# A change to a kernel

A Trainium2 kernel in Tile. Each change is traced through the code before it is run; then its result is given, and at the end why.

## The inputs

From the reference program:

~~~python
D_MODEL = 1024
BATCH = 1
SEQ = 1024
DEPTH = 2
CHUNK = 64
Q_BLOCK = 128
N_EVEN = (DEPTH + 1) // 2
N_ODD = DEPTH // 2
MLA_HEADS = 8
MLA_Q_LORA = 384
MLA_KV_LORA = 256
MLA_NOPE = 64
MLA_ROPE = 32
MLA_V = 64
SB_HEADS = 8
SB_HEAD_DIM = 64
SB_W = SB_HEADS * SB_HEAD_DIM
AB_WIDTH = MLA_HEADS * MLA_V + SB_W
AB_IN = MLA_Q_LORA + MLA_KV_LORA + MLA_ROPE + 3 * SB_W + AB_WIDTH
DIFF_HEADS = 8
DIFF_HEAD_DIM = 64
DIFF_QK = DIFF_HEADS * 2 * DIFF_HEAD_DIM
DIFF_WIDTH = DIFF_HEADS * 2 * DIFF_HEAD_DIM
DIFF_IN = 2 * DIFF_QK + 2 * DIFF_WIDTH
REL_BUCKETS = 32
REL_MAX_DIST = 128
ROPE_THETA = 10000.0
NORM_EPS = 1e-6
SUBLN_EPS = 1e-5
NEG_INF = -1e30
kernel_name = 'hybrid_mla_stickbreak_diffattn_encoder'
_drawn_inputs = setup_inputs
def setup_inputs(seed: int = 0) -> dict:
    key = jax.random.key(seed)
    ks = jax.random.split(key, 24)
    nrm = lambda k, shape, s: jax.random.normal(k, shape, jnp.float32) * s
    D = D_MODEL
    return {
        'x': nrm(ks[0], (BATCH, SEQ, D), 1.0),
        'c': nrm(ks[1], (BATCH, D), 1.0),
        'pos_offset': (jax.random.randint(ks[2], (BATCH,), 0, 64) * CHUNK).astype(jnp.int32),
        'rel_bias_table': nrm(ks[3], (REL_BUCKETS, DIFF_HEADS), 0.5),
        'ada_w': nrm(ks[4], (DEPTH, D, 3 * D), D ** -0.5),
        'ada_b': nrm(ks[5], (DEPTH, 3 * D), 0.01),
        'norm_g': 1.0 + nrm(ks[6], (DEPTH, D), 0.01),
        'final_g': 1.0 + nrm(ks[7], (D,), 0.01),
        'ab_w_in': nrm(ks[8], (N_EVEN, D, AB_IN), D ** -0.5),
        'ab_q_norm_g': 1.0 + nrm(ks[9], (N_EVEN, MLA_Q_LORA), 0.01),
        'ab_kv_norm_g': 1.0 + nrm(ks[10], (N_EVEN, MLA_KV_LORA), 0.01),
        'ab_w_uq': nrm(ks[11], (N_EVEN, MLA_Q_LORA, MLA_HEADS * (MLA_NOPE + MLA_ROPE)), MLA_Q_LORA ** -0.5),
        'ab_w_ukv': nrm(ks[12], (N_EVEN, MLA_KV_LORA, MLA_HEADS * (MLA_NOPE + MLA_V)), MLA_KV_LORA ** -0.5),
        'ab_w_out': nrm(ks[13], (N_EVEN, AB_WIDTH, D), AB_WIDTH ** -0.5),
        'dif_w_in': nrm(ks[14], (N_ODD, D, DIFF_IN), D ** -0.5),
        'dif_lam_q1': nrm(ks[15], (N_ODD, DIFF_HEAD_DIM), 0.1),
        'dif_lam_k1': nrm(ks[16], (N_ODD, DIFF_HEAD_DIM), 0.1),
        'dif_lam_q2': nrm(ks[17], (N_ODD, DIFF_HEAD_DIM), 0.1),
        'dif_lam_k2': nrm(ks[18], (N_ODD, DIFF_HEAD_DIM), 0.1),
        'dif_subln_g': 1.0 + nrm(ks[19], (N_ODD, 2 * DIFF_HEAD_DIM), 0.01),
        'dif_w_out': nrm(ks[20], (N_ODD, DIFF_WIDTH, D), DIFF_WIDTH ** -0.5),
    }
def setup_inputs(seed=0):
    import zlib
    import numpy as np
    out = dict(_drawn_inputs(seed))
    spreads = {}
    factors = {'ada_b': 4.59,
     'norm_g': 8.0,
     'final_g': 34.347,
     'ab_q_norm_g': 8.0,
     'ab_kv_norm_g': 8.0,
     'dif_lam_q1': 4.693,
     'dif_lam_k1': 6.304,
     'dif_lam_q2': 4.985,
     'dif_lam_k2': 8.0,
     'dif_subln_g': 64.0,
     'rel_bias_table': 3.043}
    for name, (base, spread) in spreads.items():
        noise = np.random.default_rng([zlib.crc32(name.encode()), seed]).standard_normal(out[name].shape)
        drawn = base * np.exp(spread * noise) if base else spread * noise
        out[name] = __import__('jax').numpy.asarray(drawn.astype(out[name].dtype))
    for name, factor in factors.items():
        out[name] = (out[name] * factor).astype(out[name].dtype)
    return out
~~~

## The kernel

This version passes the check below. Parts that the changes do not touch are left out, as marked.

~~~python
import math
from contextlib import ExitStack
import numpy as np
import concourse.bass as bass
import concourse.tile as tile
from concourse import mybir
from concourse.masks import make_identity
from concourse._compat import with_exitstack
F32 = mybir.dt.float32
F32R = mybir.dt.float32r
BF16 = mybir.dt.bfloat16
I32 = mybir.dt.int32
AF = mybir.ActivationFunctionType
ALU = mybir.AluOpType
AX = mybir.AxisListType
PSUM = bass.MemoryType.PSUM
DRAM = bass.MemoryType.DRAM
P = 128
D = 1024
S = 1024
KC = D // P
NT = S // P
NB_AB = 22
NEG = -1e30
ORDER = (4, 0, 5, 1, 6, 2, 7, 3)
LAM_INIT = 0.8 - 0.6 * math.exp(-0.3)
NREL = 1152
NZB = 4
VB0 = 2
EH = "pool"
EL = "pool"
N_FILL = (3, 3, 3, 3, 2, 2, 4, 4)
QB1 = 3
N_AHEAD = ((0, "vs", 1), (1, "zt", 2), (4, "w_st", 2), (5, "w_st", 2))
SC = "avavavvv"
LOK = lambda k, g: k in (0, 7)
WLO = ("vec", "pool")
PT1 = 3
ZB1 = 2
INV_FREQ = (
# ... lines 41 to 45 left out
BUCKET_STARTS = (
# ... lines 47 to 51 left out
def _two_pi_parts():
    rest = 2.0 * math.pi
    parts = []
    for _ in range(3):
        m, e = math.frexp(rest)
        part = math.ldexp(math.floor(m * 1024.0) / 1024.0, e)
        parts.append(part)
        rest -= part
    parts.append(rest)
    return parts
@with_exitstack
def kernel_body(ctx, tc, a, out):
    nc = tc.nc
    mm = nc.tensor.matmul
    def dma(dst, src):
        dst = dst.bitcast(F32) if dst.dtype == F32R else dst
        src = src.bitcast(F32) if src.dtype == F32R else src
        return nc.sync.dma_start(dst, src)
    const = ctx.enter_context(tc.tile_pool(name="const", bufs=1))
    wpool = ctx.enter_context(tc.tile_pool(name="wpool", bufs=2))
    rpool = ctx.enter_context(tc.tile_pool(name="rpool", bufs=16))
    dram = ctx.enter_context(tc.tile_pool(name="dram", bufs=1, space=DRAM))
    ps_s = ctx.enter_context(tc.tile_pool(name="ps_s", bufs=3, space=PSUM))
    ps_t = ctx.enter_context(tc.tile_pool(name="ps_t", bufs=2, space=PSUM))
    ps_v = ctx.enter_context(tc.tile_pool(name="ps_v", bufs=1, space=PSUM))
    ps_d = ctx.enter_context(tc.tile_pool(name="ps_d", bufs=2, space=PSUM))
    def res(name, dt=F32R):
        return rpool.tile([P, S], dt, name=name, tag="res")
    def s_bank():
        return ps_s.tile([P, 512], F32, name="sc", tag="sc")
    def t_bank():
        return ps_t.tile([P, 512], F32, name="tr", tag="tr")
    def v_bank():
        return ps_v.tile([P, 512], F32, name="pv", tag="pv")
    def d_bank():
        return ps_d.tile([P, 512], F32, name="psd", tag="psd")
    zs_d = dram.tile([4, P, S], F32, name="zs_d")
    yh_d = [dram.tile([8, P, S], F32, name=f"yh{i}_d") for i in range(2)]
    yl_d = [dram.tile([8, P, S], F32, name=f"yl{i}_d") for i in range(2)]
    cqh_d = dram.tile([3, P, S], F32, name="cqh_d")
    cql_d = dram.tile([3, P, S], F32, name="cql_d")
    ckh_d = dram.tile([2, P, S], F32, name="ckh_d")
    ckl_d = dram.tile([2, P, S], F32, name="ckl_d")
    tq_d = dram.tile([2, P, S], F32, name="tq_d")
    rq_d = dram.tile([NT, P], F32, name="rq_d")
    rkv_d = dram.tile([NT, P], F32, name="rkv_d")
    krot_d = dram.tile([P, S], F32, name="krot_d")
    xp_d = dram.tile([S, D], F32, name="xp_d")
    x1_d = dram.tile([S, D], F32, name="x1_d")
    rel_r = dram.tile([8, NREL], F32, name="rel_r")
    rel_d = dram.tile([8, 24, NREL], F32, name="rel_d")
    rin_d = dram.tile([8, NT, P], F32, name="rin_d")
    rst_d = dram.tile([8, NT, P], F32, name="rst_d")
    gate_d = dram.tile([2, D], F32, name="gate_d")
    smalls = const.tile([P, 82], F32, name="smalls")
# ... lines 107 to 109 left out
    identf = const.tile([P, P], F32, name="identf")
    make_identity(nc, identf)
    identb = const.tile([P, P], BF16, name="identb")
    make_identity(nc, identb)
    ones_sq = const.tile([P, P], F32, name="ones_sq")
    nc.gpsimd.memset(ones_sq, 1.0)
    ones = ones_sq[:, 0:1]
    mask_sb = const.tile([P, P], BF16, name="mask_sb")
# ... lines 118 to 120 left out
    mask_ch = const.tile([P, P], BF16, name="mask_ch")
    nc.gpsimd.memset(mask_ch, 0.0)
    nc.gpsimd.memset(mask_ch[0:64, 64:128], NEG)
    modc = [const.tile([P, 16], F32, name=f"modc{i}") for i in range(2)]
    gsc = [const.tile([P, 8], F32, name=f"gsc{i}") for i in range(2)]
    c_act = const.tile([P, 8], F32, name="c_act")
    neglam = const.tile([P, 1], F32, name="neglam")
    subgl = const.tile([P, 1], F32, name="subgl")
    def sub(eng, out_, x_, y_):
        return (nc.vector if eng == "vec" else nc.gpsimd).tensor_tensor(out_, x_, y_, op=ALU.subtract)
    def split(hi, lo, src, eng_hi="act", eng_lo="vec"):
        if eng_hi == "act":
            nc.scalar.copy(hi, src)
        else:
            (nc.vector if eng_hi == "vec" else nc.gpsimd).tensor_copy(hi, src)
        return sub(eng_lo, lo, src, hi.bitcast(F32))
    def wprep(src, n=1024, eng_hi="act", eng_lo="pool", alloc=None):
        st = wpool.tile([P, 1024], F32, name="w_st", tag="w_st")
        dma(st[:, :n], src)
        alloc = alloc or (lambda name: wpool.tile([P, 1024], F32R, name=name, tag=name))
        hi, lo = alloc("w_hi"), alloc("w_lo")
        split(hi[:, :n], lo[:, :n], st[:, :n], eng_hi, eng_lo)
        return hi[:, :n], lo[:, :n]
    def mm3(ps, sh, sl, mh, ml, start, stop):
        mm(ps, sh, mh, start=start, stop=False)
        mm(ps, sh, ml, start=False, stop=False)
        mm(ps, sl, mh, start=False, stop=stop)
    def dense_fm(w, rhs, evac, bank=None):
        wh, wl = (t.rearrange("p (k c) -> p k c", c=P) for t in w)
        nk = len(rhs)
        for half in range(2):
            ps = (bank or d_bank)()
            sl = slice(half * 512, half * 512 + 512)
            for k in range(nk):
                mm3(ps, wh[:, k, :], wl[:, k, :], rhs[k][0][:, sl], rhs[k][1][:, sl], k == 0, k == nk - 1)
            evac(ps, half, sl)
    def rstd_cols(pool, ss, n, scale, eps, name, extra=None):
        h, r, t = (pool.tile([P, n], F32, name=name + x, tag=name + x, bufs=2) for x in "hrt")
        if extra is None:
            nc.vector.tensor_scalar(h, ss, scale, eps, op0=ALU.mult, op1=ALU.add)
        else:
            nc.vector.scalar_tensor_tensor(t, extra, eps, extra, op0=ALU.mult, op1=ALU.mult)
            nc.vector.scalar_tensor_tensor(h, ss, scale, t, op0=ALU.mult, op1=ALU.add)
        ri = r.bitcast(I32)
        nc.vector.tensor_scalar(ri, h.bitcast(I32), 1, None, op0=ALU.logical_shift_right)
        nc.vector.tensor_scalar(ri, ri, -1, 0x5F3759DF, op0=ALU.mult, op1=ALU.add)
        nc.vector.tensor_scalar(h, h, -0.5, None, op0=ALU.mult)
        for _ in range(3):
            nc.vector.tensor_mul(t, r, r)
            nc.vector.tensor_mul(t, t, h)
            nc.vector.scalar_tensor_tensor(r, t, 1.5, r, op0=ALU.add, op1=ALU.mult)
        return r
    def row_out(pool, cols, n, dst, bank):
        tr = bank()
        nc.tensor.transpose(tr[0:n, 0:P], cols, identf)
        row = pool.tile([16, P], F32, name="row", tag="row", bufs=2)
        nc.vector.tensor_copy(row[0:n], tr[0:n, 0:P])
        dma(dst, row[0:n])
    def row_bc(src, n):
        o = src.rearrange("(o t) p -> o (t p)", o=1)
        if src.shape[0] == NT:
            return o.to_broadcast([n, S])
        return o.rearrange("o (b x) -> o b x", b=2).to_broadcast([n, 2, 256])
    def cols_bc(dg, cols, bank):
        ps = bank()
        for n in range(4):
            sl = slice(n * P, n * P + P)
            nc.vector.tensor_scalar(dg[:, sl], identf, cols[:, n:n + 1], None, op0=ALU.mult)
            mm(ps[:, sl], ones_sq, dg[:, sl], start=True, stop=True)
        return ps
    def row_sums(tile_of, nt, bank):
        ps = bank()
        for t in range(nt):
            mm(ps[:, t:t + 1], tile_of(t), ones, start=True, stop=True)
        return ps[:, 0:nt]
    def modulate(pool, hT, layer, k, sl, src, eng_hi, eng_lo):
        hf = pool.tile([P, 512], F32, name="hf", tag="hf", bufs=3)
        nc.scalar.activation(hf, src, AF.Identity, scale=gsc[layer][:, k:k + 1], bias=modc[layer][:, k:k + 1])
        return split(hT[k][0][:, sl], hT[k][1][:, sl], hf, eng_hi, eng_lo)
    def mod_finish(layer):
        nc.vector.tensor_scalar(gsc[layer], modc[layer][:, 8:16], 1.0, None, op0=ALU.add)
        nc.vector.tensor_mul(gsc[layer], gsc[layer], ng[:, layer * 8:layer * 8 + 8])
    def z_evac(z, func, scale):
        def evac(ps, half, sl):
            nc.scalar.activation(z[:, sl], ps, func, scale=scale)
            if func == AF.Sigmoid:
                nc.vector.tensor_mul(z[:, sl], z[:, sl], ps)
            else:
                nc.vector.scalar_tensor_tensor(z[:, sl], z[:, sl], 1.0, ps, op0=ALU.add, op1=ALU.mult)
        return evac
    def v_evac(vs, scale=None):
        def evac(ps, half, sl):
            if scale is None:
                nc.scalar.copy(vs[:, sl], ps)
            else:
                nc.vector.tensor_mul(vs[:, sl], ps, scale[:, sl])
        return evac
    def v_rows(vs, hi, lo, n):
        for g in range(2):
            tr = t_bank()
            for j in range(4):
                nc.tensor.transpose(tr[:, j * P:(j + 1) * P], vs[:, (4 * g + j) * P:(4 * g + j + 1) * P], identf)
            src = tr.rearrange("p (t e d) -> p t e d", t=4, e=n)
            nc.scalar.copy(hi(g), src)
            sub("vec", lo(g), src, hi(g).bitcast(F32))
    def v_pair(vs, vt):
        v_rows(vs, lambda g: vt[:, 4 * g:4 * g + 4, 0::3, :], lambda g: vt[:, 4 * g:4 * g + 4, 1:3, :], 2)
    def pieces(i):
        L = P * (i + 1)
        if i < 4:
            return [(0, L, max(256, L))]
        return [(0, 512, 512), (512, L - 512, max(256, L - 512))]
    def scores(i, pairs, mask):
        q = slice(i * P, i * P + P)
        got = []
        for lo_, n, nn in pieces(i):
            ps = s_bank()
            diag = mask is not None and lo_ <= i * P < lo_ + n
            for m, (st, mv) in enumerate(pairs):
                mm(ps[:, :nn], st[:, q], mv[:, lo_:lo_ + nn], start=m == 0, stop=not diag and m == len(pairs) - 1)
            if diag:
                mm(ps[:, i * P - lo_:i * P - lo_ + P], identb, mask, start=False, stop=True)
            got.append((ps[:, :n], slice(lo_, lo_ + n)))
        return got
    def transpose_chunk(c, pa, pb):
        tiles = []
        for j in range(c + 1):
            tr = t_bank()
            lo_ = 0 if j < c else P
            if j < c:
                nc.tensor.transpose(tr[:, 0:P], pa[:, (2 * j + 1) * P:(2 * j + 2) * P], identf)
            nc.tensor.transpose(tr[:, P:256], pb[:, (2 * j + 1) * P:(2 * j + 2) * P], identf)
            nc.tensor.transpose(tr[:, 256:384], pa[:, 2 * j * P:(2 * j + 1) * P], identf)
            nc.tensor.transpose(tr[:, 384:512], pb[:, 2 * j * P:(2 * j + 1) * P], identf)
            th = pools["pt"].tile([P, 512], F32R, name="pt_h", tag="pt_h")
            tl = pools["pt"].tile([P, 512], F32R, name="pt_l", tag="pt_l")
            if j == c:
                nc.gpsimd.memset(th[:, 0:P].bitcast(F32), 0.0)
                nc.gpsimd.memset(tl[:, 0:P].bitcast(F32), 0.0)
            split(th[:, lo_:], tl[:, lo_:], tr[:, lo_:], "act", "vec")
            tiles.append((th, tl))
        return tiles
    def pv_chunk(dst, tiles, passes):
        n = len(tiles)
        for j, tt in enumerate(tiles):
            for m in range(2):
                kb = 2 * j + 1 - m
                ps_ = passes(kb)
                for x, (st, w) in enumerate(ps_):
                    mm(dst, st, tt[w][:, m * 256:m * 256 + 256],
                       start=j == 0 and m == 0 and x == 0,
                       stop=j == n - 1 and m == 1 and x == len(ps_) - 1)
    def run_heads(weights_fn, passes, done, mid=None):
        pt = {}
        pv = None
        for idx, i in enumerate(ORDER):
            pt[i] = weights_fn(i)
            if mid is not None and idx in (3, 7):
                mid(idx // 4)
            if idx in (2, 3, 6, 7):
                c = i // 2
                b = 0 if c < 2 else 1
                if idx in (2, 6):
                    pv = v_bank()
                tiles = transpose_chunk(c, pt[2 * c], pt[2 * c + 1])
                pv_chunk(pv[:, b * 256:b * 256 + 256], tiles, passes)
                if idx in (3, 7):
                    done(pv, 0 if idx == 3 else 1)
    def w_tile(i):
        if i < 4:
            return pools["pw"].tile([P, 512], F32, name="f0", tag="f0", bufs=2)
        return pools["pw"].tile([P, 1024], F32, name="g0", tag="g0", bufs=3)
    def u_tile(i):
        if i < 4:
            return pools["pu"].tile([P, 514], F32, name="f1", tag="f1", bufs=2)
        return pools["pu"].tile([P, 1026], F32, name="g1", tag="g1", bufs=2)
    def qk_dense(w, hT, b_t, bank=None):
        a_t = pools["qk"].tile([P, S], F32R, name="qk_a", tag="qk_a")
        k_t = pools["qk"].tile([P, S], F32R, name="qk_k", tag="qk_k")
        def evac(ps, half, sl):
            split(a_t[:, sl], k_t[:, sl], ps, "act", "vec")
        dense_fm(w, hT, evac, bank)
        dma(b_t[0:64], k_t[0:64])
        dma(k_t[0:64], a_t[64:128])
        dma(a_t[64:128], a_t[0:64])
        return a_t, b_t, k_t
    def zero_lo(n, pool):
        ts = [pool.tile([P, S], F32R, name=f"qk_b{j}", tag=f"qk_b{j}", bufs=1) for j in range(n)]
        for t_ in ts:
            nc.gpsimd.memset(t_[64:128].bitcast(F32), 0.0)
        return ts
    def half_passes(vt, e):
        st = lambda kb: vt[:, kb, 2 * e:2 * e + 2, :].rearrange("p s d -> p (s d)")
        return lambda kb: [(st(kb), 0), (st(kb), 1)]
    def par_view(ap, par):
        return ap.rearrange("p (b c x) -> p c b x", b=2, c=2)[:, par]
    def halves(ap):
        return ap.rearrange("p (b x) -> p b x", b=2)
    def col(i):
        return (i // 2) % 2 * 4 + i // 4 * 2 + i % 2
    def put_y(layer, blk, par, y, keep, pool, tag_h, tag_l, bufs):
        if keep is not None:
            split(halves(keep[par][0]), halves(keep[par][1]), y, "act", "vec")
            return
        yh = pool.tile([P, 512], F32R, name="yh", tag=tag_h, bufs=bufs)
        yl = pool.tile([P, 512], F32R, name="yl", tag=tag_l, bufs=bufs)
        split(halves(yh), halves(yl), y, "act", "pool")
        dma(par_view(yh_d[layer][blk], par), halves(yh))
        dma(par_view(yl_d[layer][blk], par), halves(yl))
    def keep_y():
        return [(pools["qk"].tile([P, S], F32R, name="y_h", tag="qk_a")[:, :512],
                 pools["qk"].tile([P, S], F32R, name="y_l", tag="qk_k")[:, :512]) for _ in range(2)]
    def finish_half(pool, pv, par, e, ot):
        mine = slice(0, 64) if e == 0 else slice(64, 128)
        other = slice(64, 128) if e == 0 else slice(0, 64)
        cp = pool.tile([P, 512], F32, name="cp", tag="cp", bufs=1)
        nc.scalar.copy(cp[mine], pv[other])
        nc.vector.tensor_tensor(par_view(ot, par)[mine], halves(pv)[mine], halves(cp)[mine], op=ALU.add)
    def load_wo(layer, half, f2s, alloc, gate, eng):
        wo = {}
        for f2 in f2s:
            st = wpool.tile([P, 1024], F32, name="w_st", tag="w_st")
            dma(st, a[f"wo{layer}"][half, f2])
            st2 = st.rearrange("p (x c) -> p x c", x=2)
            for x in range(2):
                eng.tensor_tensor(st2[:, x], st2[:, x], gate, op=ALU.mult)
            hi = alloc(f"wo{layer}{half}h{f2}")
            lo = alloc(f"wo{layer}{half}l{f2}")
            split(hi, lo, st, "act", "pool")
            for x in range(2):
                wo[2 * f2 + x] = (hi[:, x * 512:x * 512 + 512], lo[:, x * 512:x * 512 + 512])
        return wo
    def load_y(layer, t, f0, n, pool=None):
        yt = []
        for src, nm in ((yh_d[layer], "hi"), (yl_d[layer], "lo")):
            if pool is None:
                y_ = wpool.tile([P, 1024], F32R, name="w_" + nm, tag="w_" + nm)
            else:
                y_ = pool.tile([P, 4 * P], F32R, name="y_" + nm, tag="y_" + nm, bufs=2)
            y_ = y_.rearrange("p (f c) -> p f c", c=P)[:, :n, :]
            dma(y_, src[f0:f0 + n, :, t * P:t * P + P].rearrange("f p c -> p f c"))
            yt.append(y_)
        return {f0 + j: (yt[0][:, j, :], yt[1][:, j, :]) for j in range(n)}
    def rows_of(y2, t, f):
        o = col(t) % 4 * P
        return {f: tuple(y_[:, o:o + P] for y_ in y2[col(t) // 4])}
    def cycle_bank():
        cyc[0] += 1
        return (s_bank, s_bank, s_bank, d_bank, d_bank)[cyc[0] % 5]()
    def out_half(ys, wo, fs, x_, xr, bank):
        ps = bank()
        for n, f in enumerate(fs):
            mm3(ps, ys[f][0], ys[f][1], wo[f][0], wo[f][1], n == 0, n == len(fs) - 1)
        nc.vector.tensor_tensor(x_, ps, xr, op=ALU.add)
    def load_gate(pool, layer, half):
        g = pool.tile([P, 512], F32, name="gate", tag="gate", bufs=1)
        dma(g, gate_d[layer:layer + 1, half * 512:half * 512 + 512].to_broadcast([P, 512]))
        return g
    def ada_sweep(pool, src, acc):
        for kk in range(KC):
            st = pool.tile([P, 2048], F32, name="ada_st", tag="ld", bufs=NLD)
            src(st, slice(kk * P, (kk + 1) * P))
            for q in range(4):
                s_, a_ = (t[:, q * 512:q * 512 + 512] for t in (st, acc))
                if kk == 0:
                    nc.vector.tensor_scalar(a_, s_, c_act[:, 0:1], None, op0=ALU.mult)
                else:
                    nc.vector.scalar_tensor_tensor(a_, s_, c_act[:, kk:kk + 1], a_, op0=ALU.mult, op1=ALU.add)
            yield kk
    def ada_cols(dst, bias, acc):
        ps = t_bank()
        for n in range(16):
            mm(ps[:, n:n + 1], acc[:, n * P:n * P + P], ones, start=True, stop=True)
        nc.vector.tensor_tensor(dst.rearrange("p (i n) -> p i n", n=8), ps[:, 0:16].rearrange("p (i n) -> p i n", n=8), bias, op=ALU.add)
    pools = {}
    cyc = [0]
    NLD = 6
    X_TAGS = [("lsq0", 1), ("lsq1", 1), ("lsq2", 1), ("zb", 2), ("zb", 2), ("lat_h", 2), ("lat_h", 2), ("lat_l", 2)]
    hT = [(res(f"h0h{k}"), res(f"h0l{k}")) for k in range(KC)]
    with tc.tile_pool(name="a0", bufs=1, reuse_waits="tile") as a0:
        sgc = a0.tile([P, 8], F32, name="sgc")
# ... lines 402 to 404 left out
        def ada_load(k):
            ada_st[k] = a0.tile([P, KC, 256], F32, name="ada_st", tag="ld", bufs=NLD)
            dma(ada_st[k].rearrange("p r c -> p (r c)"), a["ada_k"][k])
            return ada_st[k]
        xts = []
        junka = a0.tile([P, 2, D], F32, name="junka", tag="acc")
        for g in range(2):
            ss = a0.tile([P, 4], F32, name="ss", tag="ss", bufs=2)
            for j in range(4):
                t = 4 * g + j
                tag, bufs = X_TAGS[t]
                xt = a0.tile([P, D], F32, name="xt", tag=tag, bufs=bufs)
                dma(xt, a["x"][t * P:t * P + P, :])
                if j % 2:
                    junk = a0.tile([P, D], F32, name="junk", tag="junk")
# ... lines 420 to 433 left out
        def ada_block(k):
            st = ada_st[k] if k in ada_st else ada_load(k)
            ac = a0.tile([P, 256], F32, name="ack", tag="ack", bufs=2)
# ... lines 437 to 453 left out
        w3 = a0.tile([P, 2, 1024], F32R, name="w3", tag="acc")
# ... lines 455 to 464 left out
        w4 = a0.tile([P, 2, 1024], F32R, name="w4", tag="ld", bufs=NLD)
        wk = [wprep(a["w0"][19], alloc=lambda name: w4[:, 0 if name == "w_hi" else 1, :])]
        tab = a0.tile([32, 8], F32, name="tab")
        dma(tab, a["tab"])
        rows = a0.tile([8, NREL], F32, name="rows", tag="junk")
        for s3 in range(3):
            cl = slice(s3 * 384, s3 * 384 + 384)
            oh = a0.tile([32, 512], F32, name="oh", tag="hf", bufs=3)
# ... lines 473 to 477 left out
        def ada_rest():
            def src(st, r):
                dma(st[:, 0:1024], a["ada_w"][0, r, 2048:3072])
                dma(st[:, 1024:2048], a["ada_w"][1, r, 2048:3072])
            bias = adab.rearrange("p (i n) -> p i n", n=8)
            for n in range(2):
                acc = a0.tile([P, 2048], F32, name="acc", tag="acc")
                yield from ada_sweep(a0, src if n == 0 else lambda st, r: dma(st, a["ada_w"][1, r, 0:2048]), acc)
                if n == 0:
                    gt = a0.tile([P, 16], F32, name="gt")
# ... lines 488 to 492 left out
        def more(n):
            with tc.issue_after(ready.ins), tc.issue_after(behind.ins):
                for _ in range(n):
                    next(rest, None)
        def latent(nblk, w_first, gain, hi_d, lo_d, row_d, banks=None):
            tags = [("lsq0", 1), ("lsq1", 1), ("lsq2", 1)] if banks else [("zb", 2)] * 2
            sq = [a0.tile([P, S], F32, name="lsq", tag=tag, bufs=bufs) for tag, bufs in tags]
            for b in range(nblk):
                lh = a0.tile([P, S], F32R, name="lat_h", tag="lat_h", bufs=2)
                ll = a0.tile([P, S], F32R, name="lat_l", tag="lat_l", bufs=2)
                def evac(ps, half, sl):
                    nc.scalar.activation(sq[b][:, sl], ps, AF.Square)
                    nc.scalar.activation(lh[:, sl], ps, AF.Copy, scale=gain[:, b:b + 1])
                    nc.vector.scalar_tensor_tensor(ll[:, sl], ps, gain[:, b:b + 1], lh[:, sl].bitcast(F32),
                                                   op0=ALU.mult, op1=ALU.subtract)
# ... lines 508 to 520 left out
        krt = a0.tile([P, S], F32, name="krt", tag="lat_h", bufs=2)
        def kr_evac(ps, half, sl):
            nc.vector.tensor_mul(krt[:, sl], ps, cs[:, sl])
        behind = latent(3, 16, qg, cqh_d, cql_d, rq_d, first)
        with tc.issue_after(ready.ins):
            pos_i = a0.tile([P, 1], I32, name="pos_i")
            dma(pos_i, a["pos"].to_broadcast([P, 1]))
            pos_f = a0.tile([P, 1], F32, name="pos_f")
            nc.vector.tensor_copy(pos_f, pos_i)
            ar = a0.tile([P, S], F32, name="ar", tag="ld", bufs=NLD)
            dma(ar, a["arange"].to_broadcast([P, S]))
            cs = a0.tile([P, S], F32, name="cs", tag="cs")
            nred = a0.tile([P, S], F32, name="nred", tag="junk")
# ... lines 534 to 542 left out
            lamt = a0.tile([P, 4, 64], F32, name="lamt", tag="ld", bufs=NLD)
            dma(lamt.rearrange("p n d -> p (n d)"), a["lam"].to_broadcast([P, 256]))
            lj = a0.tile([P, 2, 64], F32, name="lj")
            nc.vector.tensor_mul(lj, lamt[:, 0::2, :], lamt[:, 1::2, :])
            le = a0.tile([P, 2], F32, name="le")
# ... lines 548 to 552 left out
        rqb = a0.tile([P, S], F32, name="rqb", tag="lsq2", bufs=1)
# ... lines 554 to 556 left out
        te = a0.tile([P, S], F32, name="te", tag="lsq0")
# ... lines 558 to 560 left out
        to = a0.tile([P, S], F32, name="to", tag="lsq1")
# ... lines 562 to 566 left out
        krc = a0.tile([P, S], F32, name="krc", tag="lat_l", bufs=2)
# ... lines 568 to 575 left out
        for b in range(NZB):
            z = a0.tile([P, S], F32, name="zb", tag="zb", bufs=2)
# ... lines 578 to 583 left out
    enter = lambda st, name, bufs, side="left": st.enter_context(
        tc.tile_pool(name=name, bufs=bufs, side=side, reuse_waits="tile"))
# ... lines 586 to 590 left out
    yp = enter(atb, "yp0", 2)
    mp = enter(atb, "mp", 1)
# ... lines 593 to 595 left out
    def v_tiles():
        vs = yp.tile([P, S], F32, name="vs", tag="vs", bufs=1)
        vt = yp.tile([P, NT, 4, 64], F32R, name="vt", tag="vt", bufs=VB0)
        return vs, vt
    qb = zero_lo(2, zp)
    for pr in range(4):
        ot = yp.tile([P, S], F32, name="ot", tag="ot", bufs=1)
        vs, vt = v_tiles()
# ... lines 604 to 606 left out
        zt = zp.tile([P, S], F32, name="zt", tag="zt")
        for e in range(2):
            a_t, b_t, k_t = qk[e]
            def sb_weights(i):
                L = P * (i + 1)
                u, w = u_tile(i), w_tile(i)
                nc.gpsimd.memset(u[:, L:L + 1], 1.0)
                for ps, sl in scores(i, [(a_t, k_t), (b_t, k_t)], mask_sb):
                    nc.scalar.activation(u[:, sl], ps, AF.Sigmoid, scale=-0.125)
                    nc.scalar.activation(w[:, sl], ps, AF.Sigmoid, scale=0.125)
                ur = u[:, 0:L][:, ::-1]
                nc.vector.tensor_tensor_scan(ur, ur, ur, 1.0, op0=ALU.mult, op1=ALU.bypass)
                nc.vector.tensor_mul(w[:, :L], w[:, :L], u[:, 1:L + 1])
                return w
            run_heads(sb_weights, half_passes(vt, e), lambda pv, par: finish_half(yp, pv, par, e, ot))
            if e == 0:
                qk.append(qk_dense(wprep(a["w0"][2 * pr + 1]), hT, qb[1]))
                dense_fm(wprep(a["w0"][8 + pr]), hT, z_evac(zt, AF.Sigmoid, 1.0))
        if pr < 4 - NZB:
            zm = zp.tile([P, S], F32, name="zt", tag="zt")
            dense_fm(wprep(a["w0"][12 + NZB + pr]), hT, z_evac(zm, AF.Sigmoid, 1.0))
            dma(zs_d[NZB + pr], zm)
        nc.gpsimd.tensor_mul(ot, ot, zt)
        for par in range(2):
            put_y(0, 4 + pr, par, par_view(ot, par), None, yp, "yh", "yl", 1)
    sbp.close()
    mla = ExitStack()
# ... lines 634 to 641 left out
    rkv = mp.tile([P, S], F32, name="rkv")
    dma(rkv, row_bc(rkv_d, P))
    for b in range(3):
        cq.append((res(f"cqh{b}"), res(f"cql{b}")))
# ... lines 646 to 650 left out
    kst = [(res(f"ksh{e}"), res(f"ksl{e}")) for e in range(2)]
    rr = (slice(64, 128), slice(0, 64))
    nr = (slice(0, 64), slice(64, 128))
    for half in range(2):
        sl = slice(half * 512, half * 512 + 512)
        kr_t = mp.tile([P, 512], F32, name="kr_t", tag="mq_f", bufs=2)
        dma(kr_t, krot_d[:, sl])
        for e in range(2):
            split(kst[e][0][rr[e], sl], kst[e][1][rr[e], sl], kr_t[rr[e]], "act", "pool")
    wo_alloc = lambda n: wop.tile([P, S], F32R, name=n, tag="wo")
    def rows_part(half, wo, fs, src):
        sl = slice(half * 512, half * 512 + 512)
        for t in range(NT):
            ys = load_y(0, t, fs[0], len(fs), mf)
            xr = mf.tile([P, 512], F32, name="xr", tag="xr", bufs=1)
            dma(xr, src[t * P:t * P + P, sl])
            out_half(ys, wo, fs, xr, xr, d_bank)
            dma(xp_d[t * P:t * P + P, sl], xr)
            yield
    def fill():
        for half in range(2):
            yield from rows_part(half, load_wo(0, half, (2, 3), wo_alloc, load_gate(mf, 0, half), nc.gpsimd), (4, 5, 6, 7), a["x"])
        yield from rows_part(0, wo_a, (0, 1, 2), xp_d)
    filler = fill()
    y_last = None
    def mla_prep(h):
        pr, e = divmod(h, 2)
        qh_ = qkp.tile([P, S], F32R, name="mq_h", tag="qk_a")
        ql_ = qkp.tile([P, S], F32R, name="mq_l", tag="qk_k")
        def q_evac(ps, half, sl):
            qt = mp.tile([P, 512], F32, name="mq_f", tag="mq_f", bufs=2)
            nc.vector.tensor_mul(qt, ps, tq[e][:, sl])
            split(qh_[:, sl], ql_[:, sl], qt, "act", "pool")
        def kn_evac(ps, half, sl):
            knp = mp.tile([P, 512], F32, name="kn_f", tag="mq_f", bufs=2)
            nc.vector.tensor_mul(knp, ps, rkv[:, sl])
            for e_ in range(2):
                split(kst[e_][0][nr[e_], sl], kst[e_][1][nr[e_], sl], knp[nr[e_]], "act", "pool")
        if e == 0:
            pair["wq"] = wprep(a["wuq"][pr], 768, EH, EL)
        dense_fm([w[:, e * 384:e * 384 + 384] for w in pair["wq"]], cq, q_evac)
        if e == 0:
            pair["ot"] = yp.tile([P, S], F32, name="ot", tag="ot", bufs=1)
            vs, pair["vt"] = v_tiles()
            wkv = wprep(a["wukv"][pr], 512, EH, EL)
            dense_fm([w[:, 0:256] for w in wkv], ck, v_evac(vs, rkv))
            dense_fm([w[:, 256:512] for w in wkv], ck, kn_evac)
            v_pair(vs, pair["vt"])
            pair["zt"] = mf.tile([P, S], F32, name="zt", tag="zt", bufs=1)
            dma(pair["zt"], zs_d[pr])
        return qh_, ql_
    pair = {}
    prep = mla_prep(0)
    for h in range(8):
        pr, e = divmod(h, 2)
        qh_, ql_ = prep
        vt, ot, zt = pair["vt"], pair["ot"], pair["zt"]
        if h == 6:
            wo_a = load_wo(0, 0, (0, 1), res, load_gate(mf, 0, 0), nc.gpsimd)
        if h == 7:
            y_last = keep_y()
        kh_, kl_ = kst[e]
        lst = mp.tile([P, NT], F32, name="lst", tag="lst", bufs=2)
        lst2 = mp.tile([P, 4], F32, name="lst2", tag="lst2", bufs=2)
        def mla_weights(i):
            w = w_tile(i)
            st = mp.tile([P, 3], F32, name="st", tag="st", bufs=4)
            got = scores(i, [(qh_, kh_), (qh_, kl_), (ql_, kh_)], mask_ch)
            for n, (ps, sl) in enumerate(got):
                nc.vector.reduce_max(st[:, n:n + 1], ps, axis=AX.X)
            if i < 4:
                nc.vector.tensor_scalar(st[:, 2:3], st[:, 0:1], -mscale, None, op0=ALU.mult)
            else:
                nc.vector.tensor_scalar(st[:, 2:3], st[:, 0:1], st[:, 1:2], -mscale, op0=ALU.max, op1=ALU.mult)
            c1, c2 = col(i), col(i) // 4 * 2 + i % 2
            for n, (ps, sl) in enumerate(got):
                nc.scalar.activation(w[:, sl], ps, AF.Exp, scale=mscale, bias=st[:, 2:3],
                                     accum_out=lst[:, c1:c1 + 1] if n == 0 else lst2[:, c2:c2 + 1])
            return w
        def mla_mid(par):
            c1 = slice(4 * par, 4 * par + 4)
            rl = mp.tile([P, 4], F32, name="rl", tag="rl", bufs=2)
            nc.vector.tensor_tensor(lst[:, 4 * par + 2:4 * par + 4], lst[:, 4 * par + 2:4 * par + 4],
                                    lst2[:, 2 * par:2 * par + 2], op=ALU.add)
            nc.vector.reciprocal(rl, lst[:, c1])
            row_out(mp, rl, 4, rin_d[h, c1], t_bank)
            rb = mp.tile([P, 512], F32, name="rb", tag="rb", bufs=1)
            dma(halves(rb)[nr[e]], row_bc(rin_d[h, c1], 64))
            z_ = par_view(zt, par)
            nc.gpsimd.tensor_tensor(z_[nr[e]], halves(rb)[nr[e]], z_[nr[e]], op=ALU.mult)
        def mla_done(pv, par):
            finish_half(yp, pv, par, e, ot)
            if e == 1:
                z_, o_ = par_view(zt, par), par_view(ot, par)
                nc.vector.tensor_tensor(o_, o_, z_, op=ALU.mult)
                put_y(0, pr, par, o_, y_last, yp, "yh", "yl", 1)
        run_heads(mla_weights, half_passes(vt, e), mla_done, mla_mid)
        if h < 7:
            prep = mla_prep(h + 1)
        for _ in range(N_FILL[h]):
            next(filler)
    next(filler, None)
    wo_b = load_wo(0, 1, (0, 1), wo_alloc, load_gate(mf, 0, 1), nc.gpsimd)
    hT = [(res(f"h1h{k}"), res(f"h1l{k}")) for k in range(KC)]
    mla.close()
    atb.close()
    with tc.tile_pool(name="c0", bufs=1, reuse_waits="tile") as c0:
        xr_of = lambda: c0.tile([P, D], F32, name="xr", tag="xr", bufs=2)
        junk = c0.tile([P, D], F32, name="junk")
        xr2 = [xr_of() for _ in range(2)]
        xs = {t: c0.tile([P, D], F32, name=f"x1_{t}") for t in (0, 1, 4, 5, 2, 3, 6, 7)}
        ssq = [c0.tile([P, 4], F32, name=f"ss{g}") for g in range(2)]
        for t in (0, 1, 4, 5, 2, 3, 6, 7):
            ys = load_y(0, t, 0, 3)
            ys.update(rows_of(y_last, t, 3))
            if t < 2:
                xr = wpool.tile([P, 1024], F32, name="w_st", tag="w_st")
            elif t in (4, 5):
                xr = xr2[t - 4]
            else:
                xr = xr_of()
            dma(xr, xp_d[t * P:t * P + P, :])
            for wo, fs, sl in ((wo_b, (0, 1, 2, 3), slice(512, 1024)), (wo_a, (3,), slice(0, 512))):
                out_half(ys, wo, fs, xs[t][:, sl], xr[:, sl], cycle_bank)
            dma(x1_d[t * P:t * P + P, :], xs[t])
            nc.scalar.activation(junk, xs[t], AF.Square, accum_out=ssq[t // 4][:, t % 4:t % 4 + 1])
            if t not in (3, 7):
                continue
            g = t // 4
            rs = rstd_cols(c0, ssq[g], 4, 1.0 / D, 1e-6, "rd")
            for j in range(4):
                nc.vector.tensor_scalar(xs[4 * g + j], xs[4 * g + j], rs[:, j:j + 1], None, op0=ALU.mult)
            for k in range(KC):
                tr = t_bank()
                for j in range(4):
                    nc.tensor.transpose(tr[:, j * P:(j + 1) * P], xs[4 * g + j][:, k * P:(k + 1) * P], identf)
                modulate(c0, hT, 1, k, slice(g * 512, g * 512 + 512), tr, "vec", "pool" if k % 2 else "vec")
# ... lines 788 to 794 left out
    pools["pt"] = enter(db, "pt1", PT1)
    yp = enter(db, "yp1", 1)
    qb = zero_lo(QB1, qkp)
    nq = 0
    for h in range(8):
        bank = s_bank if h == 0 else d_bank
        comps = []
        for c in range(2):
            comps.append(qk_dense(wprep(a["w1"][2 * h + c]), hT, qb[nq % QB1], bank))
            nq += 1
            if c == 0:
                vs = yp.tile([P, S], F32, name="vs", tag="vs")
                dense_fm(wprep(a["wv1"][h]), hT, v_evac(vs), bank)
                zt = yp.tile([P, S], F32, name="zt", tag="zt", bufs=ZB1)
                dense_fm(wprep(a["w1"][16 + h]), hT, z_evac(zt, AF.Tanh, 0.5), bank)
        v_t = yp.tile([P, NT, 2, 128], F32R, name="v_t", tag="v_t")
        v_rows(vs, lambda g: v_t[:, 4 * g:4 * g + 4, 0:1, :], lambda g: v_t[:, 4 * g:4 * g + 4, 1:2, :], 1)
        tz = yp.tile([P, S], F32, name="tz", tag="tz")
        rel = rel_d[h]
        dma(tz, bass.AP(tensor=rel.tensor, offset=rel.offset + 127, ap=[[NREL - 16, 8], [NREL - 1, 16], [1, S]]))
        nc.gpsimd.memset(tz[0:64, 960:1024], NEG)
        lst = yp.tile([P, NT], F32, name="lst", tag="lst", bufs=2)
        lst2 = yp.tile([P, 4], F32, name="lst2", tag="lst2", bufs=2)
        fin = []
        def diff_weights(i):
            L = P * (i + 1)
            st = yp.tile([P, 10], F32, name="st", tag="st", bufs=4)
# ... lines 822 to 840 left out
        rb = yp.tile([P, S], F32, name="rb", tag="rb")
# ... lines 842 to 859 left out
        def diff_done(pv, par):
            ov = yp.tile([P, 512], F32, name="ov", tag="ov", bufs=2)
            nc.scalar.copy(ov, pv)
            sq = yp.tile([P, 512], F32, name="sq", tag="sq", bufs=2)
            nc.scalar.activation(sq, ov, AF.Square)
            z_ = par_view(zt, par)
            nc.vector.scalar_tensor_tensor(z_, halves(ov), subgl, z_, op0=ALU.mult, op1=ALU.mult)
            fin.append(sq)
            if par == 1 and h < 7:
                diff_finish((0, 1))
# ... lines 870 to 872 left out
    wo = [load_wo(1, half, range(4), res, load_gate(yp, 1, half), nc.vector) for half in range(2)]
    order = (0, 1, 4, 5, 2, 3, 6, 7)
    ahead = {}
    for t, tag, bufs in N_AHEAD:
        ys = load_y(1, t, 0, 6)
        xa = ahead[t] = (wpool if tag == "w_st" else yp).tile([P, D], F32, name="xa", tag=tag, bufs=bufs)
# ... lines 879 to 883 left out
    with tc.tile_pool(name="e0", bufs=1, reuse_waits="tile") as e0:
        fg = e0.tile([P, D], F32, name="fg")
        dma(fg, a["final_g"].to_broadcast([P, D]))
        for t in order:
# ... lines 888 to 892 left out
            else:
                xr = wpool.tile([P, 1024], F32, name="w_st", tag="w_st")
                dma(xr, x1_d[t * P:t * P + P, :])
            xn = e0.tile([P, D], F32, name="xn", tag="xn", bufs=3)
# ... lines 897 to 899 left out
            junk = e0.tile([P, D], F32, name="junk", tag="junk", bufs=1)
            ss = e0.tile([P, 1], F32, name="ss", tag="ss", bufs=2)
# ... lines 902 to 908 left out
    def blk(w):
        k = w.shape[0] // P
        return w.reshape(k, P, w.shape[1]).transpose(1, 0, 2).reshape(P, -1)
    def wo_blk(w):
        return w.reshape(4, 2, P, 2, 512).transpose(3, 0, 2, 1, 4).reshape(2, 4, P, 1024)
    def cols(v):
        return v.reshape(-1, P).T
    w = f["ab_w_in"][0]
    cq, ckv, kr, qs, ks, vs, z = np.split(w, [384, 640, 672, 1184, 1696, 2208], axis=1)
# ... lines 918 to 944 left out
    for (s, b), (e, _) in zip(starts[:-1], starts[1:]):
# ... lines 946 to 966 left out
def kernel(**inputs):
# ... lines 968 to 972 left out
    for name, arr in arrays.items():
        aps[name] = nc.dram_tensor(f"in_{name}_dram", arr.shape, mybir.dt.from_np(arr.dtype), kind="ExternalInput").ap()
    out = nc.dram_tensor("out_0_dram", (S, D), F32, kind="ExternalOutput").ap()
# ... lines 976 to 980 left out
~~~

## The check

Each version is built for the chip and then run in the instruction-level simulator with its race detector on. The run must end, and the outputs must be finite and agree with the reference within bounds. A version can fail by a data race, a semaphore race, a deadlock, NaN or inf, wrong values, a read of memory that it has not written, or a refusal by the build. The simulator fills memory that was never written with NaN and refuses most reads of bytes that still belong to an earlier tile. Tile gives a tile its slot at its first write; tiles of one tag take their slots in the order in which the code first writes them, while other ready work may be reordered; a deadlock over slots is found when the kernel is built.

## Change 1, to the kernel above

~~~diff
--- before.py
+++ after.py
@@ -23,6 +23,7 @@
 NB_AB = 22
 NEG = -1e30
 ORDER = (4, 0, 5, 1, 6, 2, 7, 3)
+ORDER_SEQ = (0, 1, 4, 2, 3, 5, 6, 7)
 LAM_INIT = 0.8 - 0.6 * math.exp(-0.3)
 NREL = 1152
 NZB = 4
@@ -154,8 +155,8 @@
             for k in range(nk):
                 mm3(ps, wh[:, k, :], wl[:, k, :], rhs[k][0][:, sl], rhs[k][1][:, sl], k == 0, k == nk - 1)
             evac(ps, half, sl)
-    def rstd_cols(pool, ss, n, scale, eps, name, extra=None):
-        h, r, t = (pool.tile([P, n], F32, name=name + x, tag=name + x, bufs=2) for x in "hrt")
+    def rstd_cols(pool, ss, n, scale, eps, name, extra=None, bufs=2):
+        h, r, t = (pool.tile([P, n], F32, name=name + x, tag=name + x, bufs=bufs) for x in "hrt")
         if extra is None:
             nc.vector.tensor_scalar(h, ss, scale, eps, op0=ALU.mult, op1=ALU.add)
         else:
@@ -193,8 +194,8 @@
         for t in range(nt):
             mm(ps[:, t:t + 1], tile_of(t), ones, start=True, stop=True)
         return ps[:, 0:nt]
-    def modulate(pool, hT, layer, k, sl, src, eng_hi, eng_lo):
-        hf = pool.tile([P, 512], F32, name="hf", tag="hf", bufs=3)
+    def modulate(pool, hT, layer, k, sl, src, eng_hi, eng_lo, tag="hf", bufs=3):
+        hf = pool.tile([P, 512], F32, name="hf", tag=tag, bufs=bufs)
         nc.scalar.activation(hf, src, AF.Identity, scale=gsc[layer][:, k:k + 1], bias=modc[layer][:, k:k + 1])
         return split(hT[k][0][:, sl], hT[k][1][:, sl], hf, eng_hi, eng_lo)
     def mod_finish(layer):
@@ -270,22 +271,24 @@
                     mm(dst, st, tt[w][:, m * 256:m * 256 + 256],
                        start=j == 0 and m == 0 and x == 0,
                        stop=j == n - 1 and m == 1 and x == len(ps_) - 1)
-    def run_heads(weights_fn, passes, done, mid=None):
+    def run_heads(weights_fn, passes, done, mid=None, seq=False):
         pt = {}
         pv = None
-        for idx, i in enumerate(ORDER):
+        order, mids, turns = (ORDER_SEQ, (4, 7), (2, 5, 6, 7)) if seq else (ORDER, (3, 7), (2, 3, 6, 7))
+        for idx, i in enumerate(order):
             pt[i] = weights_fn(i)
-            if mid is not None and idx in (3, 7):
-                mid(idx // 4)
-            if idx in (2, 3, 6, 7):
-                c = i // 2
-                b = 0 if c < 2 else 1
-                if idx in (2, 6):
+            if mid is not None and idx in mids:
+                mid(mids.index(idx))
+            if idx in turns:
+                n = turns.index(idx)
+                c = n if seq else i // 2
+                b = c % 2 if seq else c // 2
+                if n % 2 == 0:
                     pv = v_bank()
                 tiles = transpose_chunk(c, pt[2 * c], pt[2 * c + 1])
                 pv_chunk(pv[:, b * 256:b * 256 + 256], tiles, passes)
-                if idx in (3, 7):
-                    done(pv, 0 if idx == 3 else 1)
+                if n % 2 == 1:
+                    done(pv, n // 2)
     def w_tile(i):
         if i < 4:
             return pools["pw"].tile([P, 512], F32, name="f0", tag="f0", bufs=2)
@@ -312,12 +315,14 @@
     def half_passes(vt, e):
         st = lambda kb: vt[:, kb, 2 * e:2 * e + 2, :].rearrange("p s d -> p (s d)")
         return lambda kb: [(st(kb), 0), (st(kb), 1)]
-    def par_view(ap, par):
+    def par_view(ap, par, seq=False):
+        if seq:
+            return halves(ap[:, 512 * par:512 * par + 512])
         return ap.rearrange("p (b c x) -> p c b x", b=2, c=2)[:, par]
     def halves(ap):
         return ap.rearrange("p (b x) -> p b x", b=2)
-    def col(i):
-        return (i // 2) % 2 * 4 + i // 4 * 2 + i % 2
+    def col(i, seq=False):
+        return i if seq else (i // 2) % 2 * 4 + i // 4 * 2 + i % 2
     def put_y(layer, blk, par, y, keep, pool, tag_h, tag_l, bufs):
         if keep is not None:
             split(halves(keep[par][0]), halves(keep[par][1]), y, "act", "vec")
@@ -330,12 +335,12 @@
     def keep_y():
         return [(pools["qk"].tile([P, S], F32R, name="y_h", tag="qk_a")[:, :512],
                  pools["qk"].tile([P, S], F32R, name="y_l", tag="qk_k")[:, :512]) for _ in range(2)]
-    def finish_half(pool, pv, par, e, ot):
+    def finish_half(pool, pv, par, e, ot, seq=False):
         mine = slice(0, 64) if e == 0 else slice(64, 128)
         other = slice(64, 128) if e == 0 else slice(0, 64)
         cp = pool.tile([P, 512], F32, name="cp", tag="cp", bufs=1)
         nc.scalar.copy(cp[mine], pv[other])
-        nc.vector.tensor_tensor(par_view(ot, par)[mine], halves(pv)[mine], halves(cp)[mine], op=ALU.add)
+        nc.vector.tensor_tensor(par_view(ot, par, seq)[mine], halves(pv)[mine], halves(cp)[mine], op=ALU.add)
     def load_wo(layer, half, f2s, alloc, gate, eng):
         wo = {}
         for f2 in f2s:
@@ -361,9 +366,9 @@
             dma(y_, src[f0:f0 + n, :, t * P:t * P + P].rearrange("f p c -> p f c"))
             yt.append(y_)
         return {f0 + j: (yt[0][:, j, :], yt[1][:, j, :]) for j in range(n)}
-    def rows_of(y2, t, f):
-        o = col(t) % 4 * P
-        return {f: tuple(y_[:, o:o + P] for y_ in y2[col(t) // 4])}
+    def rows_of(y2, t, f, seq=False):
+        o = col(t, seq) % 4 * P
+        return {f: tuple(y_[:, o:o + P] for y_ in y2[col(t, seq) // 4])}
     def cycle_bank():
         cyc[0] += 1
         return (s_bank, s_bank, s_bank, d_bank, d_bank)[cyc[0] % 5]()
@@ -639,7 +644,7 @@
         ck.append((res(f"ckh{b}"), res(f"ckl{b}")))
         dma(ck[b][0], ckh_d[b])
         dma(ck[b][1], ckl_d[b])
-    rkv = mp.tile([P, S], F32, name="rkv")
+    rkv = mp.tile([P, S], F32, name="rkv", tag="rkv")
     dma(rkv, row_bc(rkv_d, P))
     for b in range(3):
         cq.append((res(f"cqh{b}"), res(f"cql{b}")))
@@ -710,6 +715,7 @@
         if h == 7:
             y_last = keep_y()
         kh_, kl_ = kst[e]
+        seq = h == 7
         lst = mp.tile([P, NT], F32, name="lst", tag="lst", bufs=2)
         lst2 = mp.tile([P, 4], F32, name="lst2", tag="lst2", bufs=2)
         def mla_weights(i):
@@ -722,7 +728,8 @@
                 nc.vector.tensor_scalar(st[:, 2:3], st[:, 0:1], -mscale, None, op0=ALU.mult)
             else:
                 nc.vector.tensor_scalar(st[:, 2:3], st[:, 0:1], st[:, 1:2], -mscale, op0=ALU.max, op1=ALU.mult)
-            c1, c2 = col(i), col(i) // 4 * 2 + i % 2
+            c1 = col(i, seq)
+            c2 = i - 4 if seq else c1 // 4 * 2 + i % 2
             for n, (ps, sl) in enumerate(got):
                 nc.scalar.activation(w[:, sl], ps, AF.Exp, scale=mscale, bias=st[:, 2:3],
                                      accum_out=lst[:, c1:c1 + 1] if n == 0 else lst2[:, c2:c2 + 1])
@@ -730,21 +737,24 @@
         def mla_mid(par):
             c1 = slice(4 * par, 4 * par + 4)
             rl = mp.tile([P, 4], F32, name="rl", tag="rl", bufs=2)
-            nc.vector.tensor_tensor(lst[:, 4 * par + 2:4 * par + 4], lst[:, 4 * par + 2:4 * par + 4],
-                                    lst2[:, 2 * par:2 * par + 2], op=ALU.add)
+            if not seq:
+                nc.vector.tensor_tensor(lst[:, 4 * par + 2:4 * par + 4], lst[:, 4 * par + 2:4 * par + 4],
+                                        lst2[:, 2 * par:2 * par + 2], op=ALU.add)
+            elif par == 1:
+                nc.vector.tensor_tensor(lst[:, 4:8], lst[:, 4:8], lst2, op=ALU.add)
             nc.vector.reciprocal(rl, lst[:, c1])
             row_out(mp, rl, 4, rin_d[h, c1], t_bank)
             rb = mp.tile([P, 512], F32, name="rb", tag="rb", bufs=1)
             dma(halves(rb)[nr[e]], row_bc(rin_d[h, c1], 64))
-            z_ = par_view(zt, par)
+            z_ = par_view(zt, par, seq)
             nc.gpsimd.tensor_tensor(z_[nr[e]], halves(rb)[nr[e]], z_[nr[e]], op=ALU.mult)
         def mla_done(pv, par):
-            finish_half(yp, pv, par, e, ot)
+            finish_half(yp, pv, par, e, ot, seq)
             if e == 1:
-                z_, o_ = par_view(zt, par), par_view(ot, par)
+                z_, o_ = par_view(zt, par, seq), par_view(ot, par, seq)
                 nc.vector.tensor_tensor(o_, o_, z_, op=ALU.mult)
                 put_y(0, pr, par, o_, y_last, yp, "yh", "yl", 1)
-        run_heads(mla_weights, half_passes(vt, e), mla_done, mla_mid)
+        run_heads(mla_weights, half_passes(vt, e), mla_done, mla_mid, seq)
         if h < 7:
             prep = mla_prep(h + 1)
         for _ in range(N_FILL[h]):
@@ -752,39 +762,65 @@
     next(filler, None)
     wo_b = load_wo(0, 1, (0, 1), wo_alloc, load_gate(mf, 0, 1), nc.gpsimd)
     hT = [(res(f"h1h{k}"), res(f"h1l{k}")) for k in range(KC)]
+    xs = {}
+    ssq = [mp.tile([P, 4], F32, name=f"ss{g}") for g in range(2)]
+    def e_load(t):
+        ys = load_y(0, t, 0, 3)
+        ys.update(rows_of(y_last, t, 3, True))
+        dma(xs[t], xp_d[t * P:t * P + P, :])
+        return ys
+    def e_left(t, bank):
+        sl = slice(0, 512)
+        out_half(rows_of(y_last, t, 3, True), wo_a, (3,), xs[t][:, sl], xs[t][:, sl], bank)
+    def e_right(t, ys, bank):
+        sl = slice(512, 1024)
+        out_half(ys, wo_b, (0, 1, 2, 3), xs[t][:, sl], xs[t][:, sl], bank)
+    def e_square(t, junk):
+        dma(x1_d[t * P:t * P + P, :], xs[t])
+        nc.scalar.activation(junk, xs[t], AF.Square, accum_out=ssq[t // 4][:, t % 4:t % 4 + 1])
+    def e_norm(pool, ts):
+        g, j = divmod(ts[0], 4)
+        n = len(ts)
+        rs = rstd_cols(pool, ssq[g][:, j:j + n], n, 1.0 / D, 1e-6, f"rd{n}", bufs=1)
+        for t in ts:
+            r = rs[:, t - ts[0]:t - ts[0] + 1]
+            if t % 2:
+                nc.scalar.activation(xs[t], xs[t], AF.Copy, scale=r)
+            else:
+                nc.vector.tensor_scalar(xs[t], xs[t], r, None, op0=ALU.mult)
+    def e_mod(g, ks, bank, *hf):
+        for k in ks:
+            tr = bank()
+            for j in range(4):
+                nc.tensor.transpose(tr[:, j * P:(j + 1) * P], xs[4 * g + j][:, k * P:(k + 1) * P], identf)
+            modulate(hf[0], hT, 1, k, slice(g * 512, g * 512 + 512), tr, "vec", "pool" if k % 2 else "vec", *hf[1:])
+    xs[0] = yp.tile([P, D], F32, name="x1_0", tag="vs", bufs=1)
+    xv = yp.tile([P, 2, D], F32, name="x1_v", tag="vt", bufs=VB0)
+    xs[1], xs[2] = xv[:, 0, :], xv[:, 1, :]
+    xs[3] = mp.tile([P, D], F32, name="x1_3", tag="rkv")
+    junk = wpool.tile([P, 1024], F32, name="junk", tag="w_st")
+    for t in range(4):
+        ys = e_load(t)
+        e_left(t, d_bank)
+        e_right(t, ys, d_bank)
+        e_square(t, junk)
+    e_norm(mp, range(4))
+    e_mod(0, range(6), d_bank, mp, "mq_f", 2)
     mla.close()
     atb.close()
     with tc.tile_pool(name="c0", bufs=1, reuse_waits="tile") as c0:
-        xr_of = lambda: c0.tile([P, D], F32, name="xr", tag="xr", bufs=2)
         junk = c0.tile([P, D], F32, name="junk")
-        xr2 = [xr_of() for _ in range(2)]
-        xs = {t: c0.tile([P, D], F32, name=f"x1_{t}") for t in (0, 1, 4, 5, 2, 3, 6, 7)}
-        ssq = [c0.tile([P, 4], F32, name=f"ss{g}") for g in range(2)]
-        for t in (0, 1, 4, 5, 2, 3, 6, 7):
-            ys = load_y(0, t, 0, 3)
-            ys.update(rows_of(y_last, t, 3))
-            if t < 2:
-                xr = wpool.tile([P, 1024], F32, name="w_st", tag="w_st")
-            elif t in (4, 5):
-                xr = xr2[t - 4]
-            else:
-                xr = xr_of()
-            dma(xr, xp_d[t * P:t * P + P, :])
-            for wo, fs, sl in ((wo_b, (0, 1, 2, 3), slice(512, 1024)), (wo_a, (3,), slice(0, 512))):
-                out_half(ys, wo, fs, xs[t][:, sl], xr[:, sl], cycle_bank)
-            dma(x1_d[t * P:t * P + P, :], xs[t])
-            nc.scalar.activation(junk, xs[t], AF.Square, accum_out=ssq[t // 4][:, t % 4:t % 4 + 1])
-            if t not in (3, 7):
-                continue
-            g = t // 4
-            rs = rstd_cols(c0, ssq[g], 4, 1.0 / D, 1e-6, "rd")
-            for j in range(4):
-                nc.vector.tensor_scalar(xs[4 * g + j], xs[4 * g + j], rs[:, j:j + 1], None, op0=ALU.mult)
-            for k in range(KC):
-                tr = t_bank()
-                for j in range(4):
-                    nc.tensor.transpose(tr[:, j * P:(j + 1) * P], xs[4 * g + j][:, k * P:(k + 1) * P], identf)
-                modulate(c0, hT, 1, k, slice(g * 512, g * 512 + 512), tr, "vec", "pool" if k % 2 else "vec")
+        ys = {}
+        for t in range(4, 8):
+            xs[t] = c0.tile([P, D], F32, name=f"x1_{t}")
+            ys[t] = e_load(t)
+            e_right(t, ys[t], s_bank if t < 7 else d_bank)
+            e_left(t, d_bank)
+            e_square(t, junk)
+        e_mod(0, (6, 7), t_bank, c0)
+        e_norm(c0, range(4, 7))
+        e_norm(c0, range(7, 8))
+        e_mod(1, range(KC), t_bank, c0)
     at0.close()
     at1 = ExitStack()
     pools["qk"] = enter(at1, "qk1", QB1, "right")
~~~

### Trace

1. Hunks in order.
- `ORDER_SEQ`: a new block order, (0,1,4,2,3,5,6,7).
- `rstd_cols` and `modulate`: `bufs` and `tag` become arguments.
- `run_heads`: `seq` selects `mids`, `turns`, `c` and `b`. It touches tags f0 (bufs 2), g0 (bufs 3), pt_h/pt_l and bank pv.
- `par_view`, `col`, `finish_half`, `rows_of`: contiguous layout under `seq`.
- `rkv` gets an explicit tag.
- MLA loop: `seq = h == 7`, which changes the columns of `lst`, `lst2`, `rin_d`, `zt`, `ot` and `y_last`.
- Epilogue: rows 0-3 are handled before `mla.close()`, in tags vs, vt, rkv, w_st and mq_f. `ssq` moves to `mp`. Rows 4-7 and `e_mod(0, (6, 7))` run inside `c0`.

2. `run_heads` with seq false. The turns (2,3,6,7) give n=0..3 and i=5,1,7,3, so c=2,0,3,1 and b=c//2=1,0,1,0. `v_bank()` is taken at n=0 and n=2. `done` runs at n=1 and n=3 with par 0 and 1. This matches the old values one for one.

3. `run_heads` with seq true: are both weight tiles present at each turn?
- idx2: c=0 needs pt[0] and pt[1], written at idx 0 and 1.
- idx5: c=1 needs pt[2] and pt[3], written at idx 3 and 4.
- idx6: c=2 needs pt[4] and pt[5], written at idx 2 and 5.
- idx7: c=3 needs pt[6] and pt[7].
All are present. With b=0,1,0,1, par 0 holds queries 0-511 and par 1 holds 512-1023, as in `ap[:, 512*par:512*par+512]`.

4. Can the slots deadlock in the new order?
- f0, two slots: blocks 0 and 1 fill it. Block 2 (idx3) needs the slot of block 0, whose last readers are the transposes of c=0, traced at idx2. Block 3 takes the slot of block 1 the same way.
- g0, three slots: blocks 4, 5 and 6 fill it. Block 7 needs the slot of block 4, read last by c=2 at idx6. Of the weight tiles that turn needs only blocks 4 and 5; it also needs the pv bank.
- The pv bank is released by `done(pv, 0)`, which needs `mid(0)` at idx4. `mid(0)` reads `lst[:, 0:4]`, written by blocks 0-3.
- pt tiles: `pv_chunk` reads tile j without needing tile j+1.
No cycle forms.

5. Row sums. `pieces(i)` gives one piece for i<4, so `lst2` is written only for i=4..7, at c2=i-4=0..3. `mid(1)` at idx7 adds all four columns into `lst[:, 4:8]`, after block 7. `mid(0)` needs no add. The broadcast `row_bc` of `rin_d[7, 0:4]` yields [64,2,256] in query order, which matches the contiguous halves.

6. Heads 6 and 7 share `zt` and `ot` under different views: is the mix consistent? Both tiles are indexed by true query column, so `par_view` only selects columns.
- Head 6 (e=0, seq false) scales `zt[0:64]` and writes `ot[0:64]` over both pars, which covers all 1024 columns before head 7.
- Head 7 writes `ot[64:128]` for columns 0-511, multiplies all partitions there, and stores into `y_last[0]`.
- `rows_of(y_last, t, 3, True)` reads `y2[t//4]` at `t%4*128`. For t=5 that is `y_last[1]`, columns 128-255, queries 640-767.
The layouts agree.

7. Residual arithmetic. `xs[t]` is loaded from `xp_d`. The left half holds x plus features 4-7 and 0-2, and the right half holds x plus features 4-7, all written by `rows_part`. `out_half` adds in place with one PSUM input and one SBUF input, which is legal for VectorE. The left half adds f=3 and the right half adds f=0..3, as before. The filler yields 8+8+8=24 times and `N_FILL` sums to 24.

8. Borrowed slots, in bytes per partition.
- `xs[0]` takes 4096 B in vs, which is 4096 B.
- `xv` takes 8192 B in vt, where 8·4·64·4=8192.
- `xs[3]` takes 4096 B in rkv.
- `hf` [P,512] matches mq_f.
The old vs and rkv tiles were last read in `mla_prep(6)`. The vt tile of pair 2 is dead if that pool keeps VB0=2 slots.

On w_st (2 slots), `load_wo` for `wo_b` writes two staging tiles, and `junk` takes the first after its `split`. `load_y` uses w_hi/w_lo, freed by the matmuls of each t. Growth in `mp` is under 200 B of data plus padding. The pool total cannot be formed from the printed lines.

9. The `res` tag, 16 slots. `hT` needs 16, and `wo_a` holds 4 until `e_left(7)`. `e_mod(0, range(6))` writes 12 tiles, which fit in the 12 slots not held by `wo_a`. `kst` is among those and is released after the scores of head 7. k=6,7 are traced after `e_left(7)`. This count closes: 12+4=16.

10. Pool lifetime: who owns the bytes read inside `c0`? After `mla.close()` and `atb.close()`, the code still uses tiles of the closed pools:
- `e_square(t, junk)` for t=4..7 writes `accum_out=ssq[1][...]`, and `ssq = [mp.tile(...)]`.
- `e_norm(c0, ...)` reads `ssq[1]`.
- `e_mod(0, (6, 7), t_bank, c0)` reads `xs[0..3]`, which are tiles of `yp` and `mp`.
The printed lines `yp = enter(atb, "yp0", 2)` and `mp = enter(atb, "mp", 1)` put both pools on `atb`. The diff shows `atb.close()` retained directly before `c0` opens. So `ssq[1]` receives its first write, and with it its slot, from a pool already closed. `xs[0..3]` are read after their pools' ranges are returned.

11. Does anything keep `c0` off those bytes? `c0` holds `junk` and four `xs` (20 KiB), `hf` (6 KiB) and small tiles, and opens right after `atb` is freed; whether it reaches the bytes of `yp` or `mp` is not computed here. In contrast, `y_last` (`pools["qk"]`), `wo_b` (`wop`) and `wo_a` (`rpool`) were also read in `c0` by the old code. The stacks of `pools["qk"]` and `wop` are set in lines 586-590 and 634-641, which are left out; `at0.close()` follows `c0`. The Trainium skill does not say how a closed pool's tiles are treated.

12. The two cases that would follow from such an overlap.
- If `c0`'s first writes wait for the release of overlapping tiles (`reuse_waits="tile"`), a cycle can form. `xs[4..7]` may wait on the release of `xs[0..3]`. That release needs the transposes of k=6,7, eight `tr`-free reads in two t banks. Those transposes need only the two `tr` banks, not `hT`, so they can run early and free `xs[0..3]`. This part need not block.
- `ssq[1]` has no such escape. It is first written in `c0`, after `xs[4]` is complete. A `c0` tile over its bytes would wait on it in a cycle, and a slot request to a closed pool is an illegal use at trace time.

13. Remaining operands. `nc.scalar.activation(xs[t], xs[t], AF.Copy, scale=r)` uses a pointer scale with Copy, the form of `latent`'s `lh` line, on SBUF fp32. `rd4`, `rd3` and `rd1` each have one use at `bufs=1`. `ssq[1][:, 0:3]` and `[:, 3:4]` are written at t=4..6 and t=7 before they are read.

14. Weighing. The index work of steps 2-7 and the slot counts of steps 4, 8 and 9 close. The open fault is step 10: the first access in `c0` to a tile of a released pool, `ssq[1]` at t=4, then `xs[0..3]`. It is present on every schedule and is met while the kernel is traced, before any simulation. A build-time deadlock or a stale-tile read ranks behind it, and tolerant release handling would leave a pass. The forecast is a refusal by the build.

Verdict before the run: the build refuses it (chance of passing: 27 in 100).

### Result

The version passed the check.

## Why change 1 passed

A near version deadlocked:

~~~text
DeadlockException: Deadlock detected!
Tile f0_7562 (needed by I-7571, InstActivation from kernel.py::732) is waiting for a slot of tag 'f0' (without tag= or offset=, a tile's tag is its name) of pool 'pw0' (bufs=2); all of that tag's slots are held by f0_7542, f0_7552.
Tile sc_7646 (needed by I-7647, InstMatmult from kernel.py::241) is waiting for a slot of tag 'sc' (without tag= or offset=, a tile's tag is its name) of pool 'ps_s' (bufs=3); all of that tag's slots are held by sc_7564, sc_7589, sc_7642.
[cut]
~~~

From that version to this one (the hunks that bear on the fault; 3 others are left out):

~~~diff
--- before.py
+++ after.py
@@ -24,5 +24,5 @@
 NEG = -1e30
 ORDER = (4, 0, 5, 1, 6, 2, 7, 3)
-ORDER_SEQ = (0, 2, 1, 3, 4, 6, 5, 7)
+ORDER_SEQ = (0, 1, 4, 2, 3, 5, 6, 7)
 LAM_INIT = 0.8 - 0.6 * math.exp(-0.3)
 NREL = 1152
@@ -275,17 +275,19 @@
         pt = {}
         pv = None
-        for idx, i in enumerate(ORDER_SEQ if seq else ORDER):
+        order, mids, turns = (ORDER_SEQ, (4, 7), (2, 5, 6, 7)) if seq else (ORDER, (3, 7), (2, 3, 6, 7))
+        for idx, i in enumerate(order):
             pt[i] = weights_fn(i)
-            if mid is not None and idx in (3, 7):
-                mid(idx // 4)
-            if idx in (2, 3, 6, 7):
-                c = i // 2
+            if mid is not None and idx in mids:
+                mid(mids.index(idx))
+            if idx in turns:
+                n = turns.index(idx)
+                c = n if seq else i // 2
                 b = c % 2 if seq else c // 2
-                if idx in (2, 6):
+                if n % 2 == 0:
                     pv = v_bank()
                 tiles = transpose_chunk(c, pt[2 * c], pt[2 * c + 1])
                 pv_chunk(pv[:, b * 256:b * 256 + 256], tiles, passes)
-                if idx in (3, 7):
-                    done(pv, 0 if idx == 3 else 1)
+                if n % 2 == 1:
+                    done(pv, n // 2)
     def w_tile(i):
         if i < 4:
~~~

The tightest place is tag `f0`, `bufs=2`, for blocks 0-3 of head 7. A block's slot is freed only by `transpose_chunk(c, pt[2 * c], pt[2 * c + 1])`, traced after both blocks of the chunk. The two live `f0` tiles must therefore be one pair. The rule comes from the code and from Tile's first-write order per tag.

`ORDER_SEQ = (0, 1, 4, 2, 3, 5, 6, 7)` with turns `(2, 5, 6, 7)` keeps this. Blocks 0 and 1 are consumed at idx 2, before block 2 is written at idx 3. In `g0` (`bufs=3`), blocks 4, 5 and 6 fill the slots, and chunk 2 at idx 6 frees block 4's slot for block 7.

The near order `(0, 2, 1, 3, 4, 6, 5, 7)` put blocks 0 and 2 in both slots. Chunk 0 comes after block 1, and chunk 1 after block 3. The message shows `f0_7562`, needed by activation I-7571, waiting on `f0_7542` and `f0_7552`, which by the write order of the tag is block 1 behind blocks 0 and 2. The `sc` wait likely follows from score banks whose `Exp` cannot run. That deadlock was found at build, so it gave no program.

Tiles of `mp` and `yp` are used after `atb.close()`. The build accepted this and the simulator reported no stale read; the chip is not run.

The trace in hindsight. Step 12 went wrong: "a slot request to a closed pool is an illegal use at trace time". Step 14 repeated it as "present on every schedule". Neither rests on a printed line. The cycle over `ssq[1]` needed an overlap of bytes that no step computed.

The printed code pointed the other way. `enter` and `c0` both carry `reuse_waits="tile"`, which suggests reuse waits on each tile's last access rather than on the pool's close. The late accesses in step 10 do stand in this passing version and are no fault under the check.

Step 4 closed the real risk; `pv` is freed by the two reads in `finish_half`, which read nothing that `mid(0)` writes. Step 12's "eight `tr`-free reads" are eight transposes into two `tr` banks. The count 24 holds. Step 9 is wrong that `wo_a` holds 4 slots until `e_left(7)`. `e_left` reads only feature 3, which lies in the `hi` and `lo` tiles of `f2 = 1`, and the two tiles of `f2 = 0` are last read in `rows_part(0, wo_a, (0, 1, 2), xp_d)`. The count is 12+2=14 of 16 slots, so the 12 tiles still fit.

To carry over. When a block order changes over a tag with few slots and blocks are consumed in pairs, walk the order and check that some held slot's freeing step needs neither the write that waits for a slot nor a write behind it in the tag's order. Under `reuse_waits="tile"`, use of a tile after its pool's `close()` was accepted here and is not by itself ground to forecast a refusal.
